# A change to a kernel

A Trainium2 kernel in Tile. Each change is traced through the code before it is run; then its result is given, and at the end why.

## The inputs

From the reference program:

~~~python
D_MODEL = 1024
BATCH = 1
SEQ = 512
DEPTH = 2
GRID_W = 64
CTX_LEN = 256
HEAD_DIM = 64
A_HEADS = 8
A_KV_HEADS = 2
A_WINDOW = 128
A_BLOCK = 128
B_HEADS = 8
NA_ROWS = 8
NA_COLS = 16
QA_W = A_HEADS * HEAD_DIM
KVA_W = A_KV_HEADS * HEAD_DIM
QKVB_W = B_HEADS * HEAD_DIM
EVEN_SPLITS = (QA_W, QA_W + KVA_W, QA_W + 2 * KVA_W, QA_W + 2 * KVA_W + QKVB_W, QA_W + 2 * KVA_W + 2 * QKVB_W)
EVEN_IN = QA_W + 2 * KVA_W + 3 * QKVB_W
EVEN_OUT = (A_HEADS + B_HEADS) * HEAD_DIM
C_HEADS = 16
C_Q_RANK = 384
C_KV_RANK = 256
C_NOPE = 64
C_ROPE = 32
C_V = 64
C_IN = C_Q_RANK + C_KV_RANK + C_ROPE
C_OUT = C_HEADS * C_V
Q_BLOCK = 128
D_FF = 4 * D_MODEL
N_EVEN = (DEPTH + 1) // 2
N_ODD = DEPTH // 2
ROPE_THETA = 10000.0
NORM_EPS = 1e-6
NEG_INF = -1e30
kernel_name = 'hybrid_prefix_dit_block'
~~~

The reference program's inputs, by name, type and shape:

~~~text
x: float32 [1, 512, 1024]
c: float32 [1, 1024]
ctx: float32 [1, 256, 1024]
c_ctx: float32 [1024]
ada_w: float32 [2, 1024, 6144]
ada_b: float32 [2, 6144]
norm_mix: float32 [2, 1024]
norm_mlp: float32 [2, 1024]
mlp_w1: float32 [2, 1024, 4096]
mlp_w2: float32 [2, 4096, 1024]
e_w_in: float32 [1, 1024, 2304]
e_w_out: float32 [1, 1024, 1024]
a_q_norm: float32 [1, 64]
a_k_norm: float32 [1, 64]
a_sink: float32 [1, 8]
b_q_norm: float32 [1, 64]
b_k_norm: float32 [1, 64]
b_rpb: float32 [1, 8, 15, 31]
o_w_in: float32 [1, 1024, 672]
o_qa_norm: float32 [1, 384]
o_kva_norm: float32 [1, 256]
o_w_uq: float32 [1, 384, 1536]
o_w_ukv: float32 [1, 256, 2048]
o_qn_nope: float32 [1, 64]
o_qn_rope: float32 [1, 32]
o_kn_nope: float32 [1, 64]
o_kn_rope: float32 [1, 32]
o_w_out: float32 [1, 1024, 1024]
~~~

## The kernel

This version passes the check below. Parts that the changes do not touch are left out, as marked.

~~~python
from collections import defaultdict
from contextlib import ExitStack
import numpy as np
import concourse.bass as bass
import concourse.tile as tile
from concourse import mybir
from concourse._compat import with_exitstack
F32 = mybir.dt.float32
F32R = mybir.dt.float32r
BF16 = mybir.dt.bfloat16
AF = mybir.ActivationFunctionType
ALU = mybir.AluOpType
AX = mybir.AxisListType
NL = 512
NCX = 256
NT = NL + NCX
EPS = 1e-6
RPB_PAD = 24
SEG = ((0, NL), (NL, NCX))
WCOLS = 1024
UNITS0_OF = {"kva": 0, "qa01": 1, "qa23": 2, "kqb0": 3, "kqb1": 4, "kqb2": 5, "kqb3": 6}
class Clock:
    LAG = {("pe", "act"): 0.2, ("pe", "dve"): 0.2, ("act", "pe"): 0.25, ("dve", "pe"): 0.25, ("pool", "pe"): 0.2,
           ("pool", "dve"): 0.08, ("dma", "pe"): 0.0, (None, "pe"): 0.0}
    def __init__(self):
        self.t = defaultdict(float)
        self._done = defaultdict(lambda: (0.0, None))
        self._used = defaultdict(lambda: (0.0, None))
# ... lines 29 to 39 left out
    def done(self, a, eng="pe"):
# ... lines 41 to 92 left out
class Engine:
    def __init__(self, eng, name, clock):
        self.eng, self.name, self.clock = eng, name, clock
# ... lines 96 to 102 left out
class Ring:
    def __init__(self, clock, pool, tags, shape, dtype=F32):
        self.clock, self.pool, self.shape, self.dtype = clock, pool, shape, dtype
        self.free = [(0.0, t) for t in tags]
        self.held = {}
    def ready(self):
        return min(self.free)[0] if self.free else None
    def need(self, n):
        return Need(self, n)
    def get(self, name, shape=None, dtype=None):
        slot = min(self.free)
        self.free.remove(slot)
        t = self.pool.tile(list(shape or self.shape), dtype or self.dtype, tag=slot[1], bufs=1, name=name)
        self.clock.set_done(t, slot[0], None)
        self.clock.set_used(t, slot[0], None)
        self.held[t.tensor.name] = slot[1]
        return t
    def put(self, t):
        n = t.tensor.name
        self.free.append((self.clock.used(t), self.held.pop(n)))
class Need:
    def __init__(self, ring, n):
        self.ring, self.n = ring, n
# ... lines 126 to 128 left out
class Slots:
    def __init__(self, tiles):
        self.free = list(tiles)
        self.gone = []
    def drop(self, t):
        self.gone.append(t)
        self.free = [f for f in self.free if f is not t]
    def ready(self):
        return 0.0 if self.free else None
    def get(self):
        return self.free.pop(0)
    def put(self, t):
        if not any(t is g for g in self.gone):
            self.free.append(t)
def weave(clock, streams):
    live = []
# ... lines 145 to 212 left out
):
    nc = tc.nc
    ctx.enter_context(tc.manual_schedule())
    ck = Clock()
# ... lines 217 to 223 left out
    wp = ctx.enter_context(tc.tile_pool(name="wp", bufs=1))
    sm = ctx.enter_context(tc.tile_pool(name="sm", bufs=4))
    pp = ctx.enter_context(tc.tile_pool(name="pp", bufs=1, space=bass.MemoryType.PSUM))
# ... lines 227 to 230 left out
    def banks(*ids):
        return Ring(ck, pp, [f"b{i}" for i in ids], [128, 512])
# ... lines 233 to 276 left out
    class Weights:
        def __init__(self, seq):
            self.seq, self.at = seq, 0
            self.raws = ring(wp, "raw", 3, [128, WCOLS])
            self.his = ring(wp, "wh", 3, [128, WCOLS], F32R)
            self.los = ring(wp, "wl", 3, [128, WCOLS], F32R)
            self.loaded, self.split = [], []
            self.spare = 0
# ... lines 285 to 292 left out
        def pump(self, force=False):
            while self.loaded and self.his.ready() is not None and (
                    force or ck.done(self.loaded[0][0]) <= ck.t["pe"]):
# ... lines 296 to 303 left out
        def take(self, name):
            if not self.split:
                self.load()
                self.pump(True)
            w = self.split.pop(0)
            assert w[2] == name, (w[2], name)
            self.pump()
            return w[0:2]
        def release(self, w):
            self.his.put(w[0])
            self.los.put(w[1])
            self.pump()
    def pick(n, psum):
        a = ck.t["act"] + 0.19 + n / 1200
        d = ck.t["dve"] + 0.07 + n / (960 if psum else 1920)
        return act if a < d else dve
    def copy(dst, src, psum=True):
        e = pick(src.free_size(), psum)
        if e is act:
# ... lines 323 to 325 left out
    def pick2(n):
        d = ck.t["dve"] + 0.07 + n / 960
        p = ck.t["pool"] + 0.3 + 2.3 * n / 1000
# ... lines 329 to 332 left out
    def hi_of(dst, src, g=None):
        e = pick(src.free_size(), True)
        if e is act:
            act.activation(dst, src, AF.Copy, scale=1.0 if g is None else g)
        elif g is None:
# ... lines 338 to 340 left out
    def lo_of(dst, src, hi, g=None):
        if g is None:
# ... lines 343 to 345 left out
    def tile8(wt):
        wh, wl = wt
        return lambda k: (wh[:, k * 128:(k + 1) * 128], wl[:, k * 128:(k + 1) * 128])
    def mm3(ps, w, a, first, last):
        wh, wl = w
        ah, al = a
        mm(ps, wh, ah, start=first, stop=False)
        mm(ps, wh, al, start=False, stop=False)
        mm(ps, wl, ah, start=False, stop=last)
    def cols(hl, t0, n):
        h, l = hl
        return lambda k: (h[:, k, t0:t0 + n], l[:, k, t0:t0 + n])
    def gemm(ps, w, a, kt=8):
        for k in range(kt):
            mm3(ps, w(k), a(k), k == 0, k == kt - 1)
    def mm3t(ps, a, w, first, last):
        wh, wl = w
        ah, al = a
        mm(ps, ah, wh, start=first, stop=False)
        mm(ps, ah, wl, start=False, stop=False)
        mm(ps, al, wh, start=False, stop=last)
    UNITS0 = ["kva", "qa01", "qa23"] + [x for i in range(4) for x in (f"kqb{i}", f"vb{i}")]
    seq = []
    for i, u in enumerate(UNITS0):
        if u[0] == "v":
            seq.append((e_w_v[int(u[2])], u))
        else:
            seq += [(e_w_in[UNITS0_OF[u], j], f"{u}_{j}") for j in range(2)]
    seq += [(e_w_out[m], f"eo{m}") for m in range(8)]
    def mlp_seq(layer):
        for c in range(4):
            for f in range(8):
                yield mlp_w1[layer, c * 8 + f], f"w1_{layer}_{c}_{f}"
# ... lines 379 to 388 stand in the diff
    sT = cp.tile([128, 8, 32], F32, name="sT")
    mod = [cp.tile([128, 48, 2], F32, name=f"mod{i}") for i in range(2)]
    def silu():
        dve.memset(sT, 0.0)
        e_c = sm.tile([128, 8, 2], F32, tag="ec", bufs=1, name="e_c")
        act.activation(e_c, cc_sb, AF.Exp, scale=-1.0)
        dve.tensor_scalar(e_c, e_c, 1.0, None, op0=ALU.add)
# ... lines 396 to 398 left out
    def ada_load(ring_, layer, j, e, k):
        raw = ring_.get(f"ada_raw{layer}{j}{e}{k}", [128, 4, 256])
        src = ada_w[layer, k * 128:(k + 1) * 128, j * 2048:(j + 1) * 2048]
# ... lines 402 to 407 left out
    def ada_finish(ps, mring, rows_, layer, j):
        row = rows_.get(f"ada_row{layer}{j}", [128, 512])
        copy(row, ps)
        yield [row, mring]
        pt = mring.get(f"ada_pt{layer}{j}", [128, 4, 128])
# ... lines 413 to 415 left out
        for cond in range(2):
            dve.tensor_tensor(
                mod[layer][:, 16 * j:16 * j + 16, cond].rearrange("p (g c) -> p g c", g=4),
                pt.rearrange("p c (g o) -> p o g c", g=4)[:, cond],
                adab_sb[:, layer, 16 * j:16 * j + 16].rearrange("p (g c) -> p g c", g=4),
                op=ALU.add,
            )
        mring.put(pt)
    def ada_stream(bank, mring, rows_, parts):
        steps = [(layer, j, e, k) for layer, j in parts for e in range(2) for k in range(8)]
        W.spare = 1
        yield [W.raws]
        nxt = ada_load(W.raws, *steps[0])
        ps = None
        for i, (layer, j, e, k) in enumerate(steps):
            raw = nxt
            yield [raw] + ([bank] if ps is None else [])
            if ps is None:
                ps = bank.get(f"ada_ps{layer}{j}")
            ada_mm(ps, e, k, raw)
            W.raws.put(raw)
            if i + 1 < len(steps):
                nxt = ada_load(W.raws, *steps[i + 1])
            if k == 7 and e == 1:
                yield [rows_]
                yield from ada_finish(ps, mring, rows_, layer, j)
                bank.put(ps)
                ps = None
        W.spare = 0
        W.load()
    def coefs(layer, which):
        a = cp.tile([128, 8, 2], F32, name=f"coef{layer}{which}")
        sc = mod[layer][:, 24 * which + 8:24 * which + 16, :]
        for cond in range(2):
            dve.scalar_tensor_tensor(
                a[:, :, cond], sc[:, :, cond], 1.0, norms_sb[:, which, layer, :],
                op0=ALU.add, op1=ALU.mult)
        return a, mod[layer][:, 24 * which:24 * which + 8, :]
    def gate(layer, which):
        return mod[layer][:, 24 * which + 16:24 * which + 24, :]
# ... lines 456 to 471 left out
    def run(g):
        for _ in g:
            pass
# ... lines 475 to 478 left out
    def spread(r, y, t0, n, p=(0, 128)):
        for t in range(n // 128):
            c = t0 // 128 + t
            mm(r[p[0]:p[1], t * 128:(t + 1) * 128], y[:, c:c + 1].to_broadcast([128, p[1] - p[0]]), ident,
               start=True, stop=True, skip_group_check=True)
    class Fold:
        def __init__(self, mring, xt, T, cf, tags, name):
            self.x, self.T, self.cf, self.name, self.mring = xt, T, cf, name, mring
            self.hh = area(tags[0]).tile([128, 8, T + 2], F32R, tag=tags[0], name=f"hh_{name}")
            self.hl = area(tags[1]).tile([128, 8, T + 2], F32R, tag=tags[1], name=f"hl_{name}")
            b = cf[1]
            copy(self.hh[:, :, NL:NL + 2], b, False)
            dve.tensor_tensor(self.hl[:, :, NL:NL + 2], b, self.hh[:, :, NL:NL + 2].bitcast(F32), op=ALU.subtract)
            self.parts = [(0, 0, NL, 0)] + ([(1, NL, NCX, NL + 2)] if T == NT else [])
        def put(self, k):
            a = self.cf[0]
            for si, t0, n, c0 in self.parts:
                act.activation(self.hh[:, k, c0:c0 + n], self.x[:, k, t0:t0 + n], AF.Copy, scale=a[:, k, si:si + 1])
                dve.scalar_tensor_tensor(self.hl[:, k, c0:c0 + n], self.x[:, k, t0:t0 + n], a[:, k, si:si + 1],
                                         self.hh[:, k, c0:c0 + n].bitcast(F32), op0=ALU.mult, op1=ALU.subtract)
            sq = sqs().get(f"nsq_{self.name}{k}")
            act.activation(sq[:, 0:self.T], self.x[:, k, 0:self.T], AF.Square)
            if k == 0:
                self.acc = sq
            elif k < 7:
                pool.tensor_tensor(self.acc[:, 0:self.T], self.acc[:, 0:self.T], sq[:, 0:self.T], op=ALU.add)
                sqs().put(sq)
            else:
                self.last = sq
        def stat(self):
            nb = self.T // 128
            st = self.mring.get(f"nst_{self.name}", [128, 16])
            for i, sq in enumerate((self.acc, self.last)):
                stats(st, sq, i, 2, nb)
                sqs().put(sq)
            box = []
            run(rsq([(st[:, 0:nb], 0, 1.0 / 1024)], nb, self.name, box))
            self.mring.put(st)
            self.r = qgs().get(f"fr_{self.name}")
            return box[0]
        def spread(self, y):
            for si, t0, n, _ in self.parts:
                r = self.mring.get(f"nr_{self.name}{si}")
                spread(r, y, t0, n)
                copy(self.r[:, t0:t0 + n], r[:, 0:n])
                self.mring.put(r)
        def free(self):
            qgs().put(self.r)
        def segs(self):
# ... lines 528 to 530 left out
        def evac(self, ps, seg, dst, box):
            _, _, parts, sh = seg
            if sh is not None:
                b = sm.tile([128, 2], F32, tag="bs", bufs=6, name=f"bs_{ps.tensor.name}")
                dve.tensor_copy(b, ps[:, sh:sh + 2])
                box.append(b)
            for si, t0, n, o in parts:
                dve.tensor_tensor(dst[:, t0:t0 + n], ps[:, o:o + n], self.r[:, t0:t0 + n], op=ALU.mult)
    class Half:
        def __init__(self, name, emit, locs, chunks, dst, ready, sdone=None, vdone=None, sink=None):
            self.name, self.emit, self.locs, self.chunks, self.dst, self.ready = name, emit, locs, chunks, dst, ready
            self.sdone, self.vdone, self.sink = sdone or (lambda: None), vdone or (lambda: None), sink
            self.vready = lambda: True
            self.scored = 0
            self.p = [None, None]
    class LazyV:
        def __init__(self, f):
            self.f = f
        def __getitem__(self, h):
            return self.f(h)
    def scores(halves, S, P, sums, h, turn):
        for i, hf in enumerate(halves):
# ... lines 553 to 590 left out
            for l in ls:
                S.put(l)
# ... lines 593 to 595 left out
            hf.two = bool(loc) or sink is not None
# ... lines 597 to 599 left out
    def values(halves, M, O, P, PT, RB, sums):
        for hf in halves:
# ... lines 602 to 605 left out
            def pv(ci):
                kn, v, b0, nb, _ = hf.chunks[ci]
# ... lines 608 to 611 left out
                PT.put(pts.pop(ci))
            for ci in range(nch):
                kn, v, b0, nb, cs = hf.chunks[ci]
                w = nb * 128
                yield [M, PT] + hf.p
# ... lines 617 to 621 left out
                pts[ci] = PT.get(f"pt_{hf.name}{ci}")
                copy(pts[ci][0:kn, 0:2 * w], pt[0:kn, 0:2 * w])
                M.put(pt)
                if ci == nch - 1:
                    for p in hf.p:
                        P.put(p)
                if ci:
                    yield [pts[ci - 1]] + ([O] if o is None else [])
                    if o is None:
                        o = O.get(f"o_{hf.name}")
# ... lines 632 to 646 left out
            yield [RB]
            rb = RB.get(f"rb_{hf.name}")
# ... lines 649 to 651 left out
            RB.put(rb)
            O.put(o)
            hf.vdone()
    def gemms(jobs, M):
        for job in jobs:
            yield [job.ready]
            yield from job.gemm(M)
            job.done = True
    def preps(jobs, M):
        for job in jobs:
            yield [lambda: job.done or job.early]
            yield from job.prep(M)
            job.prepped = True
    def finishes(jobs, M):
        for job in jobs:
            yield [lambda: job.prepped]
            yield from job.finish(M)
    class Job:
        def __init__(self, name, ready=None):
            self.name, self.ready = name, ready or (lambda: True)
            self.done, self.early, self.prepped = False, False, False
        def prep(self, M):
            yield from ()
    class Wide(Job):
# ... lines 676 to 681 stand in the diff
            w = tile8(wt)
            for i, seg in enumerate(self.segs):
                t0, n = seg[0], seg[1]
                a = cols(self.a, t0, n)
                yield [M, wt[0], wt[1], self.a[0], self.a[1]]
                ps = M.get(f"g_{self.name}{t0}")
                for k in range(8):
                    mm3(ps[:, 0:n], w(k), a(k), k == 0, k == 7)
                    if k < 7:
                        yield []
                if i == len(self.segs) - 1:
                    W.release(wt)
                self.evac(ps, seg)
                M.put(ps)
    GCUTS = [(0, 64), (64, 128), (192, 128), (320, 128), (448, 64), (512, 128), (640, 128)]
    def square(dst, src):
        n = src.free_size()
        if ck.t["act"] + 0.19 + n / 1200 < ck.t["pool"] + 0.3 + 2.3 * n / 1000:
# ... lines 700 to 712 left out
    def mixer0(hh, hl, ap, oT):
        S, O, M, A = banks(0, 1, 2), banks(3), banks(4, 5, 6), banks(7)
        P = ring(ap, "P", 3, [128, 2, 648])
        PT = ring(ap, "PT", 3, [128, 512])
        RB = ring(ap, "rb", 1, [128, 256])
        SU = ring(ap, "su", 3, [128, 2, 2, 2])
        QK = ring(ap, "s", 10, [128, NT], F32R)
        RAW = ring(ap, "ur", 5, [128, 2, 256])
        SQ = ring(ap, "usq", 2, [128, 512])
        VT = ring(ap, "vt", 1, [128, NT])
# ... lines 723 to 736 left out
        jobs, halves, named, finished = [], [], {}, []
        ha = lambda k, b: (hh[:, k, b * 128:(b + 1) * 128], hl[:, k, b * 128:(b + 1) * 128])
        class Unit(Job):
            def __init__(self, name, tiles):
                super().__init__(name)
                self.early = True
                self.tiles = tiles
                self.normed = [t for t in tiles if t[0] != "v"]
                self.cw = 128 * len(self.normed)
                self.r, self.out = [], {}
            def weights(self, wt):
                return lambda k: tuple(x[:, (k % 4) * 256:(k % 4 + 1) * 256] for x in wt[k // 4])
            def gemm(self, M):
                wt = [W.take(f"{self.name}_{j}") for j in range(2)]
                w = self.weights(wt)
                for b in range(3):
                    yield [M, RAW, wt[0][1], wt[1][1]]
                    ps = M.get(f"g_{self.name}{b}", [128, 2, 256])
                    for i in range(2):
                        for k in range(8):
                            mm3t(ps[:, i, :], ha(k, 2 * b + i), w(k), k == 0, k == 7)
                            if b == 2 and i == 1 and k == 3:
                                W.release(wt[0])
                            if k % 2 and not (i == 1 and k == 7):
                                yield []
                    if b == 2:
                        W.release(wt[1])
                    self.evac(b, [ps[:, i, :] for i in range(2)], ps)
                    M.put(ps)
            def evac(self, b, parts, whole=None):
                r = RAW.get(f"ur_{self.name}{b}", [128, 2, self.cw])
                if self.cw == 256 and whole is not None:
                    copy(r, whole)
                elif whole is not None:
                    copy(r, whole[:, :, 0:128])
                    copy(va[:, 2 * b:2 * b + 2, :], whole[:, :, 128:256])
                else:
                    for i, p in enumerate(parts):
                        copy(r[:, i, :], p[:, 0:128])
                        copy(va[:, 2 * b + i, :], p[:, 128:256])
                self.r.append(r)
# ... lines 778 to 838 left out
            def turn(self, x, sn, t, u):
# ... lines 840 to 861 left out
        class V(Wide):
            def __init__(self, i, box):
                super().__init__(f"vb{i}", (hh, hl), SEG)
                self.box = box
            def begin(self):
                yield [VT]
                self.vt = VT.get(f"vt_{self.name}")
            def evac(self, ps, seg):
                t0, n = seg
                if t0 == 0:
                    copy(self.vt[:, 0:NL].rearrange("p (g r j) -> p r g j", g=8, r=8),
                         ps.rearrange("p (r g j) -> p r g j", r=8, g=8))
                else:
                    copy(self.vt[:, t0:t0 + n], ps[:, 0:n])
# ... lines 876 to 896 left out
        def qk(ps, h, q, qc, kd, kl, k0, n, last=True):
# ... lines 898 to 903 left out
        def window_pair(i):
            g = i // 2
            key = ("qa01", "qa23")[i // 2], i % 2
# ... lines 907 to 947 left out
        def na_pair(i):
# ... lines 949 to 951 left out
            class KQ(Unit):
                def gemm(self, M):
                    yield [TO]
                    t = TO.get(f"toep{i}")
                    for r in range(8):
                        o0 = 2 * i * 480 + (7 - r) * 32
                        pool.dma_start(t[r * 16:r * 16 + 16, :], rpb[:, o0:o0 + 736])
                    box["toep"] = t
                    yield from super().gemm(M)
                def prep(self, M):
                    if i == 0:
                        BT.free.append((ck.used(tab), "z1"))
# ... lines 964 to 972 left out
                    yield from super().prep(M)
            jobs.append(KQ(kn_, [("k", 3, None, g_kb, 8), ("q", 2, None, g_qb, 4)]))
            jobs.append(V(i, box))
            kk = lambda h: (named[kn_, 0][h], named[kn_, 0][2])
            q = lambda: named[kn_, 1]
            def cemit(blocks):
                def emit(h, c):
                    for b, n in enumerate(blocks):
                        qk(c[:, b, :], h, q(), n * 128, *kk(h), NL, NCX)
# ... lines 982 to 996 left out
            for f in range(2):
                ns = (2 * f, 2 * f + 1)
                chunks = list(ctxc)
                for c, (c0, kn) in enumerate(((0, 64), (64, 128), (192, 128), (320, 128), (448, 64))):
# ... lines 1001 to 1003 left out
                def dst(o, r, f=f):
                    d = oT[:, 4 + i, 0:NL].rearrange("p (r c j) -> p c r j", r=8, c=4)
# ... lines 1006 to 1010 left out
                halves.append(Half(f"b{i}{f}", cemit(ns), [local(f)], chunks, dst, ready, sdone))
                halves[-1].vready = lambda: vn_ in named
            def dstc(o, r):
                dve.tensor_tensor(oT[:, 4 + i, NL:NT], o, r, op=ALU.mult)
# ... lines 1015 to 1021 left out
            halves.append(Half(f"bc{i}", cemit((4, 5)), [], ctxc, dstc, ready, sdonec, vdonec))
            halves[-1].vready = lambda: vn_ in named
# ... lines 1024 to 1027 left out
        wt = [W.take(f"kva_{j}") for j in range(2)]
        w = kva.weights(wt)
        six = banks(0, 1, 2, 3, 4, 5)
        ps = [six.get(f"g_kva{b}", [128, 256]) for b in range(6)]
        for k in range(8):
            for b in range(6):
                mm3t(ps[b], ha(k, b), w(k), k == 0, k == 7)
        for b in range(3):
            kva.evac(b, [ps[2 * b], ps[2 * b + 1]])
        for x in wt:
            W.release(x)
        kva.done = True
        turn = [0]
        weave(ck, [values(halves, M, O, P, PT, RB, SU), scores(halves, S, P, SU, 0, turn), scores(halves, S, P, SU, 1, turn), finishes(jobs, M), preps(jobs, M),
                   ada_stream(A, M, PT, [(0, 1), (0, 2)]), gemms(jobs[1:], M)])
    def mixer1(fold):
        S, O, M = banks(0, 1, 2, 4), banks(3), banks(5, 6, 7)
        lr = big.tile([128, 2, 3072], F32R, tag="A", name="lr")
        kb = big.tile([128, 8, NT], F32R, tag="B", name="kb")
        zt = late.tile([128, 4096], F32, tag="oT1", name="zt")
        zq = zt[:, 0:1536].rearrange("p (k t) -> p k t", k=3)
        zkv = zt[:, 1536:3072].rearrange("p (k t) -> p k t", k=2)
        rope = zt[:, 3072:4096].rearrange("p (a t) -> p a t", a=2)
        act.dma_start(rope[64:96], rope96_in)
        tab = late.tile([128, 640], F32, tag="rope", name="ropeq")
        act.dma_start(tab, ropeq_in)
        qcos, qsin = tab[:, 0:128].rearrange("p (b d) -> p b d", b=4), tab[:, 128:].rearrange("p (x d) -> p x d", d=32)
        cq = tuple(lr[:, s, 0:1536].rearrange("p (k t) -> p k t", k=3) for s in range(2))
        ckv = tuple(lr[:, s, 1536:3072].rearrange("p (k t) -> p k t", k=2) for s in range(2))
        named, jobs, fins, halves, lateP = {}, [], [], [], {}
        sq_, qg_ = sqs(), qgs()
        R = slice(64, 96)
        a3 = (fold.hh, fold.hl)
        class Low(Wide):
            def __init__(self, name, k, nk, z, dst, gcol, rank, segs, sh):
                super().__init__(name, a3, segs)
                self.k, self.nk, self.z, self.dst, self.gcol, self.rank, self.sh = k, nk, z, dst, gcol, rank, sh
            def begin(self):
                yield [qg_]
                self.t, self.b = qg_.get(f"lt_{self.name}"), []
            def evac(self, ps, seg):
                fold.evac(ps, seg, self.t, self.b)
                z = self.z[:, self.k]
                for si, t0, n, o in seg[2]:
                    act.activation(z[:, t0:t0 + n], self.t[:, t0:t0 + n], AF.Identity, bias=self.b[0][:, si:si + 1])
            def finish(self, M):
                T = self.dst[0].shape[2]
# ... lines 1075 to 1094 left out
                for t0, n in SEG[:1 + (T == NT)]:
                    yield [box[0], M]
                    r = M.get(f"lr_{self.name}{t0}")
                    spread(r, box[0], t0, n)
# ... lines 1099 to 1105 left out
        class Rot(Wide):
            def __init__(self):
                super().__init__("oi5", a3, fold.segs())
            def begin(self):
                yield [qg_]
                self.t, self.b = qg_.get("kr_t"), []
            def evac(self, ps, seg):
                fold.evac(ps, seg, self.t, self.b)
                for si, t0, n, o in seg[2]:
                    act.activation(self.t[R, t0:t0 + n], self.t[R, t0:t0 + n], AF.Identity,
                                   bias=self.b[0][R, si:si + 1])
            def gemm(self, M):
                yield from super().gemm(M)
                fold.free()
                mlapool()
            def finish(self, M):
# ... lines 1122 to 1132 left out
                yield from rsq([(st[:, 0:6], 0, 1.0 / 32)], 6, "kr", box)
                M.put(st)
                yield [M, lambda: len(sq_.free) == 2, sq_]
                pr = M.get("pr_kr")
                mm(pr[R, :], perm9[R, :], kg[R, 0:NL], start=True, stop=True)
                t1, t2 = sq_.get("t1_kr"), sq_.get("t2_kr")
                dve.tensor_tensor(t1[R, 0:NL], pr[R, :], rope[R, 1, :], op=ALU.mult)
                M.put(pr)
                dve.scalar_tensor_tensor(t2[R, 0:NL], kg[R, 0:NL], g_kr[R], rope[R, 0, :], op0=ALU.mult, op1=ALU.mult)
                dve.tensor_tensor(t2[R, 0:NL], t2[R, 0:NL], t1[R, 0:NL], op=ALU.add)
                for t0, n in SEG:
                    yield [M, box[0]]
                    r = M.get(f"r_kr{t0}")
                    spread(r, box[0], t0, n, (64, 96))
                    if t0 == 0:
                        dve.tensor_tensor(t1[R, t0:t0 + n], t2[R, 0:NL], r[R, 0:n], op=ALU.mult)
# ... lines 1149 to 1154 left out
                for j in (0, 4):
                    act.activation(kb[R, j + 1:j + 4, :], kb[R, j:j + 1, :].bitcast(F32).to_broadcast([32, 3, NT]),
                                   AF.Copy)
                sq_.put(t1)
                sq_.put(t2)
                named["kr"] = True
        for k in range(2):
            jobs.append(Low(f"oi{3 + k}", k, 2, zkv, ckv, 10, 256, fold.segs(), {} if k == 0 else jobs[0].sh))
# ... lines 1163 to 1178 stand in the diff
        def out_tile():
            if "o" not in lateP:
                lateP["o"] = late.tile([128, 8, NL], F32, tag="oT1", name="oT1")
            return lateP["o"]
        class SlotView:
            def __init__(self, key):
                self.key = key
            @property
            def free(self):
                return lateP[self.key].free if lateP else []
            def ready(self):
                return lateP[self.key].ready() if lateP else None
            def get(self, name=None, shape=None):
# ... lines 1192 to 1208 stand in the diff
                    lent.append(out_tile().rearrange("p k t -> p (k t)")[:, 6 * NL:6 * NL + NT].rearrange(
                        "p (k c m) -> p k c m", k=3, c=2))
                    VS.put(lent[0])
                elif self.i == 6:
                    VS.drop(lent[0])
                yield [qg_, VS]
                self.raw = qg_.get(f"kr_{self.name}", [128, 6, 128])
                self.box["v"] = VS.get()
                wt = W.take(self.name)
                for b in range(3):
                    yield [M, wt[0], wt[1], ckv[0], ckv[1]]
                    ps = M.get(f"g_{self.name}{b}", [128, 2, 256])
                    for i in range(2):
                        for k in range(2):
                            mm3t(ps[:, i, :], tok(ckv, k, 2 * b + i),
                                 tuple(x[:, k * 256:(k + 1) * 256] for x in wt), k == 0, k == 1)
                        if i == 0:
                            yield []
                    if b == 2 and self.i % 2:
                        W.release(wt)
# ... lines 1229 to 1231 left out
                wts["kv"] = wt
# ... lines 1233 to 1246 left out
            def finish(self, M):
                raw = self.raw
                yield [lambda: len(KS.free) >= 2, raw]
                kts = [KS.get(), KS.get()]
                for t0, n, bs in ((0, NL, range(4)), (NL, NCX, range(4, 6))):
# ... lines 1252 to 1254 left out
                        pe.transpose(ps[:, b * 128 - t0:b * 128 - t0 + 128], raw[:, b, :], ident)
                    for h in range(2):
                        p = slice(64 * h, 64 * h + 64)
                        hi_of(kts[h][0][0:64, t0:t0 + n], ps[p, 0:n], g_kn[p])
                        lo_of(kts[h][1][0:64, t0:t0 + n], ps[p, 0:n], kts[h][0][0:64, t0:t0 + n], g_kn[p])
                    M.put(ps)
                qg_.put(raw)
# ... lines 1262 to 1268 stand in the diff
                w2, w01 = wts["kv"], W.take(self.name)
                ws = [tuple(x[:, k * 384:(k + 1) * 384] for x in w01) for k in range(2)]
                ws.append(tuple(x[:, 512:896] for x in w2))
                for b in range(4):
                    yield [M, w01[0], w01[1], cq[0], cq[1]] + ([qg_] if b % 2 == 0 else [])
                    if b % 2 == 0:
                        self.raw.append(qg_.get(f"qr_{self.name}{b}", [128, 2, 384]))
                    ps = M.get(f"g_{self.name}{b}", [128, 384])
# ... lines 1277 to 1280 left out
                    if b == 3:
                        W.release(w2)
                        W.release(w01)
                    copy(self.raw[b // 2][:, b % 2, :], ps)
                    M.put(ps)
            def prep(self, M):
                hd = lambda r: r.rearrange("p b (h d) -> p (b h) d", d=96)
                ss = sm.tile([128, 32], F32, tag="ssq", bufs=2, name=f"ss_{self.name}")
                for b, raw in enumerate(self.raw):
# ... lines 1290 to 1300 left out
                for b, raw in enumerate(self.raw):
# ... lines 1302 to 1312 left out
            def out(self, p, M):
                qs = []
                for h in range(2):
                    yield [Q, M] + self.raw
                    q = Q.get()
# ... lines 1318 to 1328 left out
                        qg_.put(r)
        class Second(Job):
            def __init__(self, uq):
                super().__init__(uq.name + "b")
                self.uq, self.done, self.prepped = uq, True, True
            def finish(self, M):
                yield from self.uq.out(1, M)
# ... lines 1336 to 1343 stand in the diff
                kh, kl = box["k"][h]
                qh, ql = box["q"][h]
                for j, (a, b) in enumerate(((qh, kh), (qh, kl), (ql, kh))):
                    mm(ps, a[:, n * 128:n * 128 + 128], b[:, k0:k0 + w], start=j == 0, stop=j == 2,
                       skip_group_check=True)
            def cemit(f):
                def emit(h, c):
                    for b in range(2):
                        qk(h, c[:, b, :], 2 * f + b, NL, NCX)
                return emit
            def local(n):
                def emit(h, s):
                    qk(h, s, n, 0, NL)
                    return [(s, n % 2, NL, None)]
                return emit
            ready = lambda: "k" in box and "q" in box and "kr" in named
            vs = lambda c: LazyV(lambda h: box["v"][:, c // 2, c % 2, 64 * h:64 * h + 64])
            for f in range(2):
# ... lines 1362 to 1365 left out
                def sdone(f=f):
                    if f == 1:
                        for q in box["q"]:
                            Q.put(q)
                        for k in box["k"]:
                            KS.put(k)
                def vdone(f=f):
                    if f == 1:
                        VS.put(box["v"])
                halves.append(Half(f"c{i}{f}", cemit(f), [local(2 * f), local(2 * f + 1)], chunks, dst, ready, sdone,
                                   vdone))
# ... lines 1377 to 1383 stand in the diff
                                 op0=ALU.mult, op1=ALU.add)
    def out_proj(M, o, xt, g, segs, name, fold, order):
        for m in range(8):
            wt = W.take(f"{name}{m}")
            w = tile8(wt)
            pss = []
            for si, (t0, n) in enumerate(segs):
                ps = M.get(f"ps_{name}{m}{si}")
                a = cols(o, t0, n)
                for i, k in enumerate(order):
                    mm3(ps[:, 0:n], w(k), a(k), i == 0, i == 7)
                pss.append(ps)
            W.release(wt)
            for si, (t0, n) in enumerate(segs):
                add_res(xt, m, pss[si], g, t0, n, si)
                M.put(pss[si])
            fold.put(m)
    def mlp(M, layer, fold, xt, g, tags, side, nxt):
        T = fold.T
        segs = SEG[:1 + (T == NT)]
# ... lines 1404 to 1411 stand in the diff
            uh = area(tags[0]).tile([128, 8, T], F32R, tag=tags[0], name=f"uh{layer}{c}")
            ul = area(tags[1]).tile([128, 8, T], F32R, tag=tags[1], name=f"ul{layer}{c}")
            for f in range(8):
                first = c == 0 and f == 0
                name = f"{layer}_{c}_{f}"
                wt = W.take(f"w1_{name}")
                w = tile8(wt)
                box = []
                pss = []
                for seg in fold.segs():
                    ps = M.get(f"p1_{name}{seg[0]}")
                    a = cols((fold.hh, fold.hl), seg[0], seg[1])
                    for k in range(7 if first else 8):
                        mm3(ps[:, 0:seg[1]], w(k), a(k), k == 0, k == 7)
                    pss.append((ps, seg, a))
                if first:
                    y = fold.stat()
                    for ps, seg, a in pss:
                        mm3(ps[:, 0:seg[1]], w(7), a(7), False, True)
                    fold.spread(y)
                W.release(wt)
                r = qgs().get(f"r_{name}")
                for ps, seg, _ in pss:
                    fold.evac(ps, seg, r, box)
                    M.put(ps)
                    for si, t0, n, o in seg[2]:
                        act.activation(r[:, t0:t0 + n], r[:, t0:t0 + n], AF.Relu, bias=box[0][:, si:si + 1])
# ... lines 1439 to 1441 left out
                split(uh[:, f, 0:T], ul[:, f, 0:T], u[:, 0:T])
                sqs().put(u)
                along()
            if c == 3:
                fold.free()
            for m in range(8):
                wt = W.take(f"w2_{layer}_{c}_{m}")
                w = tile8(wt)
# ... lines 1450 to 1460 stand in the diff
                    M.put(pss[si])
                if c == 3:
                    if nxt is None:
                        sp.dma_start(out[m * 128:(m + 1) * 128, :], xt[:, m, 0:NL])
                    else:
                        nf.put(m)
                along()
        return nf
    hh = big.tile([128, 8, NT], F32R, tag="A", name="hh_a0")
    hl = big.tile([128, 8, NT], F32R, tag="B", name="hl_a0")
    allb = banks(0, 1, 2, 3, 4, 5, 6)
    with tc.tile_pool(name="az", bufs=1) as az:
        azr = Ring(ck, az, [f"az{i}" for i in range(16)], [128, 1024])
        azq = Ring(ck, az, [f"aq{i}" for i in range(3)], [128, NT])
        raws = [[ada_load(azr, 0, 0, e, k) for k in range(8)] for e in range(2)]
        W.load()
# ... lines 1477 to 1492 left out
        for t0, n in SEG:
            r = allb.get(f"nr_a0{t0}")
            spread(r, box[0], t0, n)
            rs.append(r)
        for k in range(8):
            for r, (t0, n) in zip(rs, SEG):
# ... lines 1499 to 1508 left out
        for k in range(8):
            for si, (t0, n) in enumerate(SEG):
                dve.tensor_scalar(x_sb[:, k, t0:t0 + n], x_sb[:, k, t0:t0 + n], a[:, k, si:si + 1], b[:, k, si:si + 1],
# ... lines 1512 to 1515 left out
    oT = big.tile([128, 8, NT], F32, tag="x", name="oT")
    ORDER = list(range(8))
    with tc.tile_pool(name="at0", bufs=1) as ap0:
        mixer0(hh, hl, ap0, oT)
    late = ctx.enter_context(tc.tile_pool(name="late", bufs=1))
    oh = big.tile([128, 8, NT], F32R, tag="A", name="oh0")
    ol = big.tile([128, 8, NT], F32R, tag="B", name="ol0")
    for k in ORDER:
        split(oh[:, k, :], ol[:, k, :], oT[:, k, :])
    x1 = big.tile([128, 8, NT], F32, tag="x", name="x1")
    for k in range(0, 8, 2):
        sp.dma_start(x1[:, k:k + 2, 0:NL], xv[:, k:k + 2])
        sp.dma_start(x1[:, k:k + 2, NL:NT], cv[:, k:k + 2])
    M = banks(0, 1, 2, 3, 4, 5, 6)
    fold = Fold(M, x1, NT, coefs(0, 1), ("C", "D"), "m0")
    out_proj(M, (oh, ol), x1, gate(0, 0), SEG, "eo", fold, ORDER)
# ... lines 1532 to 1539 stand in the diff
    for k in range(8):
        split(oh1[:, k, :], ol1[:, k, :], oT1[:, k, :])
    M = banks(0, 1, 2, 3, 4, 5, 6, 7)
    fold = Fold(M, x1, NL, coefs(1, 1), ("B", "D"), "m1")
    out_proj(M, (oh1, ol1), x1, gate(1, 0), SEG[:1], "oo", fold, list(range(8)))
    mlp(M, 1, fold, x1, gate(1, 1), ("A", "oT1"), None, None)
def _constants():
    f = np.float32
# ... lines 1548 to 1551 left out
    t = np.arange(NL)
    row, col = t // 64, t % 64
    def table(dim):
        half = dim // 4
        inv = (f(10000.0) ** (-np.arange(half, dtype=f) / f(half))).astype(f)
        c, s = np.zeros((dim, NL), f), np.zeros((dim, NL), f)
        for p, pos in enumerate((row, col)):
# ... lines 1559 to 1590 left out
def _layout(i):
# ... lines 1592 to 1609 left out
    kr = i["o_kn_rope"][0]
    cols = [two(i["a_q_norm"][0]), two(i["a_k_norm"][0]), two(i["b_q_norm"][0]), two(i["b_k_norm"][0]),
            two(i["o_kn_nope"][0]), pad(np.concatenate([i["o_qn_nope"][0], i["o_qn_rope"][0]])),
            np.concatenate([kr, kr, kr, kr])]
    cols += list(i["o_qa_norm"][0].reshape(3, 128)) + list(i["o_kva_norm"][0].reshape(2, 128))
    d["gains"] = np.stack(cols, 1)
# ... lines 1616 to 1619 left out
    w = i["o_w_in"][0]
    d["o_w_in"] = _tiles(np.concatenate([w[:, 0:640], w[:, 576:672], w[:, 576:608]], 1))
    ukv = i["o_w_ukv"][0].reshape(256, 16, 2, 64)
    kv = np.concatenate([_tiles(ukv[:, :, s].reshape(256, 1024)) for s in range(2)], 3).reshape(8, 128, 512)
    uq = _tiles(i["o_w_uq"][0], 384).reshape(4, 128, 1152)
    d["o_w_qkv"] = np.concatenate([kv[0::2], uq[:, :, 768:], uq[:, :, 0:768], kv[1::2]], 2)
# ... lines 1626 to 1646 left out
~~~

## The check

Each version is built for the chip and then run in the instruction-level simulator with its race detector on. The run must end, and the outputs must be finite and agree with the reference within bounds. A version can fail by a data race, a semaphore race, a deadlock, NaN or inf, wrong values, a read of memory that it has not written, or a refusal by the build. The simulator fills memory that was never written with NaN and refuses most reads of bytes that still belong to an earlier tile. Tile gives a tile its slot at its first write; tiles of one tag take their slots in the order in which the code first writes them, while other ready work may be reordered; a deadlock over slots is found when the kernel is built.

## Change 1, to the kernel above

~~~diff
--- before.py
+++ after.py
@@ -379,10 +379,10 @@
             for m in range(8):
                 yield mlp_w2[layer, c, m], f"w2_{layer}_{c}_{m}"
     seq += list(mlp_seq(0))
-    seq += [(o_w_in[t], f"oi{t}") for t in (3, 4, 0, 1, 2, 5)]
+    seq += [(o_w_in[t], f"oi{t}") for t in (3, 4, 0, 1, 2)]
     for i in range(4):
-        seq += [(o_w_qkv[i, :, 0:896], f"kv{2 * i}"), (o_w_qkv[i, :, 896:1664], f"uq{i}"),
-                (o_w_qkv[i, :, 1664:2176], f"kv{2 * i + 1}")]
+        seq += [(o_w_qkv[i, :, 0:896], f"kv{2 * i}")] + ([(o_w_in[5], "oi5")] if i == 0 else [])
+        seq += [(o_w_qkv[i, :, 896:1664], f"uq{i}"), (o_w_qkv[i, :, 1664:2176], f"kv{2 * i + 1}")]
     seq += [(o_w_out[m], f"oo{m}") for m in range(8)]
     seq += list(mlp_seq(1))
     W = Weights(seq)
@@ -676,6 +676,27 @@
         def __init__(self, name, a, segs, ready=None):
             super().__init__(name, ready)
             self.a, self.segs = a, segs
+        def first(self, M, fold):
+            for _ in self.begin():
+                pass
+            wt = W.take(self.name)
+            w = tile8(wt)
+            pss = []
+            for seg in self.segs:
+                ps = M.get(f"g_{self.name}{seg[0]}")
+                a = cols(self.a, seg[0], seg[1])
+                for k in range(7):
+                    mm3(ps[:, 0:seg[1]], w(k), a(k), k == 0, False)
+                pss.append((ps, seg, a))
+            y = fold.stat()
+            for ps, seg, a in pss:
+                mm3(ps[:, 0:seg[1]], w(7), a(7), False, True)
+            W.release(wt)
+            fold.spread(y)
+            for ps, seg, a in pss:
+                self.evac(ps, seg)
+                M.put(ps)
+            self.done = True
         def gemm(self, M):
             yield from self.begin()
             wt = W.take(self.name)
@@ -1163,16 +1184,14 @@
         lat_segs = [(256, 258, [(0, 256, 256, 0)], 256), (0, 256, [(0, 0, 256, 0)], None)]
         for k in range(3):
             jobs.append(Low(f"oi{k}", k, 3, zq, cq, 7, 384, lat_segs, {} if k == 0 else jobs[2].sh))
-        jobs.append(Rot())
         fins += jobs
+        VS = Slots([late.tile([128, 3, 2, 128], F32, tag="V", name="V0")] +
+                   [fold.x[:, 3 * j:3 * j + 3, NL:NT].rearrange("p k (c m) -> p k c m", c=2) for j in range(2)])
         KS = Slots([(kb[0:96, j], kb[0:96, 4 + j]) for j in range(4)])
         def mlapool():
             pc = late.tile([128, 6 * NT + 1536], F32, tag="C", name="P1")
             pd = late.tile([128, 4096], F32R, tag="D", name="D1")
             lateP["P"] = Slots([pc[:, j * 2 * NT:(j + 1) * 2 * NT].rearrange("p (b t) -> p b t", b=2) for j in range(3)])
-            vs_ = [late.tile([128, 3, 2, 128], F32, tag=f"V{j}", name=f"V{j}") for j in range(1)]
-            vs_ += [fold.x[:, 3 * j:3 * j + 3, NL:NT].rearrange("p k (c m) -> p k c m", c=2) for j in range(2)]
-            lateP["V"] = Slots(vs_)
             lateP["Q"] = Slots([(pd[0:96, j * 1024:j * 1024 + 512], pd[0:96, j * 1024 + 512:(j + 1) * 1024])
                                 for j in range(4)])
             lateP["PT"] = Slots([pc[:, 6 * NT + j * 512:6 * NT + (j + 1) * 512] for j in range(3)])
@@ -1192,17 +1211,15 @@
                 return lateP[self.key].get()
             def put(self, t):
                 lateP[self.key].put(t)
-            def drop(self, t):
-                lateP[self.key].drop(t)
         lent = []
-        P, PT, Q, VS = (SlotView(k) for k in ("P", "PT", "Q", "V"))
+        P, PT, Q = (SlotView(k) for k in ("P", "PT", "Q"))
         RB = ring(late, "rb", 1, [128, 256])
         SU = ring(late, "su", 3, [128, 2, 2, 2])
         wts = {}
         tok = lambda a, k, b: (a[0][:, k, b * 128:(b + 1) * 128], a[1][:, k, b * 128:(b + 1) * 128])
         class KV(Job):
             def __init__(self, i, box):
-                super().__init__(f"kv{i}", lambda: "oi4" in named and bool(lateP))
+                super().__init__(f"kv{i}", lambda: "oi4" in named)
                 self.i, self.box = i, box
             def gemm(self, M):
                 if self.i == 2:
@@ -1262,7 +1279,7 @@
                 self.box["k"] = kts
         class UQ(Job):
             def __init__(self, i, boxes):
-                super().__init__(f"uq{i}", lambda: "oi2" in named and bool(lateP))
+                super().__init__(f"uq{i}", lambda: "oi2" in named)
                 self.i, self.boxes = i, boxes
                 self.raw = []
             def gemm(self, M):
@@ -1336,8 +1353,10 @@
         boxes = [{} for _ in range(8)]
         for i in range(0, 8, 2):
             trio = [KV(i, boxes[i]), UQ(i // 2, boxes[i:i + 2]), KV(i + 1, boxes[i + 1])]
+            if i == 0:
+                trio.insert(1, Rot())
             jobs += trio
-            fins += trio + [Second(trio[1])]
+            fins += trio + [Second(trio[-2])]
         def pair(i):
             box = boxes[i]
             def qk(h, ps, n, k0, w):
@@ -1377,7 +1396,9 @@
         for i in range(8):
             pair(i)
         turn = [0]
-        weave(ck, [values(halves, M, O, P, PT, RB, SU), scores(halves, S, P, SU, 0, turn), scores(halves, S, P, SU, 1, turn), finishes(fins, M), preps(jobs, M), gemms(jobs, M)])
+        jobs[0].first(M, fold)
+        weave(ck, [values(halves, M, O, P, PT, RB, SU), scores(halves, S, P, SU, 0, turn),
+                   scores(halves, S, P, SU, 1, turn), finishes(fins, M), preps(jobs, M), gemms(jobs[1:], M)])
         return lateP["o"]
     def add_res(xt, m, ps, g, t0, n, si):
         dve.scalar_tensor_tensor(xt[:, m, t0:t0 + n], ps[:, 0:n], g[:, m, si:si + 1], xt[:, m, t0:t0 + n],
@@ -1404,8 +1425,8 @@
         step = [0]
         def along():
             step[0] += 1
-            while side is not None and step[0] >= 1.2:
-                step[0] -= 1.2
+            while side is not None and step[0] >= 0.9:
+                step[0] -= 0.9
                 next(side, None)
         nf = None
         for c in range(4):
@@ -1450,11 +1471,12 @@
                 if c == 3 and m == 0 and nxt is not None:
                     run(side)
                     nf = nxt()
-                pss = []
-                for si, (t0, n) in enumerate(segs):
-                    ps = M.get(f"p2_{layer}{c}{m}{si}")
-                    gemm(ps[:, 0:n], w, cols((uh, ul), t0, n))
-                    pss.append(ps)
+                pss = [M.get(f"p2_{layer}{c}{m}{si}") for si in range(len(segs))]
+                u2 = [cols((uh, ul), t0, n) for t0, n in segs]
+                for ks in (range(7), (7,)):
+                    for ps, u, (t0, n) in zip(pss, u2, segs):
+                        for k in ks:
+                            mm3(ps[:, 0:n], w(k), u(k), k == 0, k == 7)
                 W.release(wt)
                 for si, (t0, n) in enumerate(segs):
                     add_res(xt, m, pss[si], g, t0, n, si)
@@ -1532,8 +1554,6 @@
     side = ada_stream(banks(7), M, qgs(), [(1, 0), (1, 1), (1, 2)])
     fold = mlp(M, 0, fold, x1, gate(0, 1), ("A", "B"), side,
                lambda: Fold(M, x1, NT, coefs(1, 0), ("C", "D"), "a1"))
-    y = fold.stat()
-    fold.spread(y)
     oT1 = mixer1(fold)
     oh1 = big.tile([128, 8, NL], F32R, tag="A", name="oh1")
     ol1 = late.tile([128, 8, NL], F32R, tag="C", name="ol1")
~~~

### Trace

1. Hunks in order.
 - seq: `oi5` moves from after `oi2` to between `kv0` and `uq0`.
 - `Wide.first`: new. Takes `M` banks for every seg, runs k 0..6, calls `fold.stat()`, runs k 7, then `fold.spread(y)`, `evac`, `M.put`.
 - mixer1: `Rot` leaves the first job list. `VS` becomes a plain `Slots` made early (tag "V" instead of "V0", plus two views of `fold.x`); `lateP["V"]` and `SlotView.drop` go.
 - `KV` and `UQ` readiness loses `bool(lateP)`.
 - `Rot()` goes in at index 1 of the first trio; `Second(trio[-2])`.
 - weave: `jobs[0].first(M, fold)` runs first, and gemms take `jobs[1:]`.
 - mlp: the side rate is 0.9 instead of 1.2; in w2 k 7 runs last, over both segs.
 - Main: `fold.stat()` and `fold.spread(y)` before `mixer1` are removed.

2. Weight order. Jobs are oi3, oi4, oi0, oi1, oi2, kv0, oi5 (`super().__init__("oi5", ...)`), uq0, kv1, then trios. The sequence reads (3,4,0,1,2), kv0, oi5, uq0, kv1, kv2, ... `first` takes oi3 and gemms begin with oi4. `assert w[2] == name` holds. For i=0 `trio[-2]` of [KV0, Rot, UQ0, KV1] is UQ0; for the other trios of three it is the UQ. This closes.

3. Jobs and streams. `first` sets `self.done = True`, so `preps` passes `job.done or job.early` for oi3, and `finishes` follows through `prepped`. `for _ in self.begin()` ignores the yielded need and calls `qg_.get`; `run(side)` and the w1 loops are finished, so their rows should be back. The size of that ring is left out.

4. Does KV0 before Rot touch memory that is not there? KV0 writes a `VS` slot, formerly made in `mlapool`; `VS` is now built before that. V0 has 3*2*128*4 = 3072 bytes in either version. The other two are columns NL:NT of `fold.x`, whose last readers are `Fold.put` calls inside mlp. `mlapool` still runs only at the end of `Rot.gemm`, which is now the last reader of tags C and D. UQ0 comes after Rot in `gemms`, so `Q` and `P` exist by then. This closes for the printed lines. `kb[R]` is written by Rot and rows 0:64 by `KV.finish`; scores wait for `"kr" in named`.

5. The lent slot. `KV` i=2 calls `out_tile()`, which shares tag "oT1" with `zt`, and `rope` lies in `zt` and is read by `Rot.finish`. Can KV2 now come before `Rot.finish`? It comes after Rot, UQ0 and KV1 in gemms, and depends on how many `qg_` slots are free. That number is in left-out lines, so this stays open and carries no weight.

6. PSUM in `first`. Who owns the banks? `M` in mixer1 is `banks(5, 6, 7)`, a new Ring with every slot at time 0.0. `slot = min(self.free)` gives (0.0,"b5") for the first seg and (0.0,"b6") for the second. `fold.segs()` is left out; 770 columns (`T + 2`) need at least two pieces of at most 512, so at least b5 and b6 are held. They have k 0..6 accumulated, stay unfinished until `mm3(..., w(7), a(7), False, True)`, and stay unread until `self.evac`.

7. `fold.stat()` uses `self.mring.get(f"nst_...")`. Which ring is that? The fold was made by `lambda: Fold(M, x1, NT, coefs(1, 0), ("C", "D"), "a1")` with the outer `M = banks(0, 1, 2, 3, 4, 5, 6)`. That is a different Ring object over the same tags b0..b6, with its own free list, in which nothing records that mixer1 holds b5 and b6. In the earlier version stat and spread ran before any mixer1 bank was taken, so no overlap existed. In mlp's own `first` branch the p1 tiles and the stat tile come from one ring. Here they do not.

8. Which bank does the outer ring give? It hands out the slot with the earliest last use, so in-order puts make it a queue. By hand, with two segs per pass:
 - Start: 0,1,2,3,4,5,6.
 - `out_proj` eo: 8*2 = 16 gets, a rotation of 2, giving 2,3,4,5,6,0,1.
 - mlp c=0 f=0: p1 takes 2 and 3 and holds them; stat takes 4 and returns it; spread takes 5, then 6; then 2 and 3 return. Queue: 0,1,4,5,6,2,3.
 - The rest of c=0: 7*2 + 8*2 = 30 gets. c=1..3: 3*(16+16) = 96. Together 126 = 18*7, no rotation.
 - `ada_finish` takes one `mring` slot for each of (1,0), (1,1), (1,2): 3 gets, a rotation of 3 wherever they fall. The 0.9 rate changes only their moment, and after `run(side)` all are done.
 - Queue at mixer1: 5,6,2,3,0,1,4.
 So nst takes b5, nr for seg 0 takes b6, and nr for seg 1 takes b2. The count assumes that last-use times follow put order; the code of `used` is left out. Without the count, three distinct outer banks out of seven would still often include b5 or b6.

9. What follows from nst on b5? The pool has `bufs=1` for tag b5. `g_oi3...` was first written by its k=0 matmul, before the first write of nst. The nst tile can have the slot only after the g tile's last accessor. Those accessors are the k=7 matmul and `fold.evac`, both issued later.
 - nst's matmul (in `stats`) waits for b5 to be released.
 - The release waits for `fold.evac(ps, ...)`, which multiplies by `self.r`.
 - `self.r` is filled by `fold.spread(y)`, and y comes from `rsq` over nst.
 This closes a cycle. On TensorE alone the k=7 matmuls of g also stand behind nst's matmul, and `tc.manual_schedule()` keeps each engine's instructions in the written order, so they cannot overtake. The build finds this as a slot deadlock.

10. If nst had drawn another bank, would nr meet the same? Yes: `fold.spread(y)` comes before `self.evac`, so an nr tile on b5 or b6 waits for an evac that needs `self.r`. By the count, nr for seg 0 takes b6, a second cycle of the same kind.

11. Remaining places. In w2 the accumulation sets k==0 start and k==7 stop for each ps; the two segs lie in different banks, so one start flag cannot clear the other's bits. `W.release(wt)` follows all matmuls. The last `put` of u tiles precedes their reads in w2. These close.

12. Weighing. The weights, job order and w2 reordering close; the `zt` reuse is open on left-out lines. The two rings over the same PSUM tags meet in `first`: b5 and b6 are held while the fold's ring hands out b5 for its statistics, and the held tile cannot be released without those statistics. This is met at the first job of mixer1, at build time. The doubt left is the exact order of last-use times. A deadlock is forecast.

Verdict before the run: it deadlocks (chance of passing: 14 in 100).

### Result

The version deadlocked.

~~~text
DeadlockException: Deadlock detected!
Tile raw_oi5_9737 (needed by I-9738, InstDMACopy from kernel.py::99) is waiting for a slot of tag 'raw1' of pool 'wp' (bufs=1); all of that tag's slots are held by raw_oi1_9510.
Tile nst_a1_9702 (needed by I-9703, InstMatmult from kernel.py::99) is waiting for a slot of tag 'b5' of pool 'pp' (bufs=1); all of that tag's slots are held by g_oi3512_9658.
If the tiles on a line above must be live at the same time, raise bufs= for their tag or give some of them another tag.
  line 1663, in kernel: with tile.TileContext(nc) as tc:
~~~

## Trying a fix

Steps 7 to 9 found it: nst_a1_9702 comes from the fold's old ring and waits for b5, held by g_oi3512_9658 from mixer1's ring. raw_oi5_9737 behind raw_oi1_9510 is likely a consequence. The statistics and spread tiles must draw from the ring that records the held banks.

~~~diff
--- before.py
+++ after.py
@@ -689,4 +689,5 @@
                     mm3(ps[:, 0:seg[1]], w(k), a(k), k == 0, False)
                 pss.append((ps, seg, a))
+            fold.mring = M
             y = fold.stat()
             for ps, seg, a in pss:
~~~

With likely two segments, the gemm tiles hold b5 and b6 and b7 is free. nst takes b7 and returns it, then each nr tile takes and returns it before the next, so none waits for a held tile. Three banks suffice exactly. The oT1 reuse by KV2 before Rot.finish, open in step 5, could still show, since the first fault may have hidden it. A pass is likely. Chance of passing: 82 in 100.

The patched version passed the check.

The run confirms that one shared free list ends the deadlock; it was the simulator's check, not a run on a chip. The patch cures the fault for the check and keeps all of the change. It gives up bank choice: with likely two pieces held, nst and both nr tiles take b7 in turn. The oT1 risk did not show. That raw_oi5 waits as a consequence rests partly on left-out lines, as the try's "likely" says, but one line removed both waits. No other printed place needs the mend.

## Why change 1 failed

The rule comes from the code and the message: with `bufs=1`, a tile can have a bank only when the last accessor of the tile before it is done, and a `Ring` prevents a circular wait only among tiles that it hands out itself. Before the change, `fold.stat()` and `fold.spread(y)` ran ahead of any mixer1 bank, so the two free lists over the same tags never held a bank at the same time.

On a chip. The build stops while the instructions are being ordered, so no program exists and nothing reaches a chip.

The trace in hindsight. Steps 7 to 9 decided it and hold: the second ring over the same tags, then b5 for nst and the loop through `self.r`. The count in step 8 recomputes (16 gets, then 30 + 96 = 126 = 18*7, then 3). It rested on the left-out code of `used`, as step 3 did on the unseen row ring. The message names the piece starting at 512 as b5's holder, which fits step 6's first get if that piece comes first. Step 11 misstates one point: the u tiles that `sqs().put(u)` returns are not read in w2, which reads `uh` and `ul`; the slip changes nothing. The second cycle on b6 in step 10 is not shown by the message. The `zt` doubt of step 5 stayed open in the failing run; the patched version passed with those lines untouched, so the reuse does no harm there.

To carry over. When a helper holding PSUM tiles is made to call an object that draws from its own stored ring, check whether both rings hand out the same one-buffer tags, and whether the held tile's last reader needs the inner result.
